# A change to a kernel

A Trainium2 kernel in raw Bass. Each change is traced through the code before it is run; then its result is given, and at the end why.

## The inputs

From the reference program:

~~~python
D_MODEL = 1024
BATCH = 1
SEQ = 256
DEPTH = 2
N_MIXERS = 3
D_PLE = 256
NORM_EPS = 1e-6
Q_BLOCK = 128
NEG_INF = -1e30
MLA_HEADS = 16
MLA_Q_RANK = 384
MLA_KV_RANK = 256
MLA_NOPE = 64
MLA_ROPE = 32
MLA_V = 64
ROPE_THETA = 10000.0
DIL_PATTERNS = ((128, 1), (512, 4), (2048, 16))
DIL_GROUPS = len(DIL_PATTERNS)
DIL_HEADS = 16
DIL_HEAD_DIM = 64
REL_BUCKETS = 32
REL_MAX_DIST = 2048
FOX_HEADS = 16
FOX_HEAD_DIM = 64
D_FF = -(-8 * D_MODEL // (3 * 256)) * 256
GRID_W = 64
CTX_LEN = 256
EPS = 1e-6
NEG_INF_2 = -1e30
DA_HEADS = 4
DA_HEAD_DIM = 64
DA_QK_WIDTH = DA_HEADS * 2 * DA_HEAD_DIM
DA_V_WIDTH = DA_HEADS * 2 * DA_HEAD_DIM
ROPE_AXIS = DA_HEAD_DIM // 2
ROPE_HALF = ROPE_AXIS // 2
SG_CHUNK = 128
SG_GROUPS = 4
SG_WIDTH = 512
SG_GROUP_DIM = SG_WIDTH // SG_GROUPS
NA_HEADS = 8
NA_HEAD_DIM = 64
NA_WIDTH = NA_HEADS * NA_HEAD_DIM
NA_ROWS_MAX = 8
NA_COLS = 16
N_BRANCH = 3
BRANCH_WIDTH = 512
OFF_KA = 0
OFF_VA = OFF_KA + DA_QK_WIDTH
OFF_KC = OFF_VA + DA_V_WIDTH
def setup_inputs(seed=0):
    out = dict(first_inputs(seed))
    for name, value in second_inputs(seed + 1).items():
        if name != "x":
            out[name + "_2"] = value
    return out
def setup_inputs(seed=0):
    import zlib
    import numpy as np
    out = dict(_drawn_inputs(seed))
    spreads = {}
    factors = {'b_ada_2': 4.078,
     'g_norm_mix_2': 8.0,
     'g_norm_ffn_2': 8.0,
     'da_lambda_2': 8.0,
     'da_subln_g_2': 8.0,
     'sg_ln_g_2': 8.0,
     'sg_ln_b_2': 8.0,
     'sg_b_2': 8.0,
     'na_rpb_2': 8.0,
     'moe_b_group_2': 8.0,
     'moe_b_router_2': 8.0,
     'g_final_2': 2.823}
    for name, (base, spread) in spreads.items():
        noise = np.random.default_rng([zlib.crc32(name.encode()), seed]).standard_normal(out[name].shape)
        drawn = base * np.exp(spread * noise) if base else spread * noise
        out[name] = jnp.asarray(drawn.astype(out[name].dtype))
    for name, factor in factors.items():
        out[name] = (out[name] * factor).astype(out[name].dtype)
    return out
~~~

## The kernel

This version passes the check below. Parts that the changes do not touch are left out, as marked.

~~~python
import math
from contextlib import ExitStack
import numpy as np
import concourse.bass as bass
from concourse import mybir
F32 = mybir.dt.float32
F32R = mybir.dt.float32r
I32 = mybir.dt.int32
U32 = mybir.dt.uint32
ALU = mybir.AluOpType
ACT = mybir.ActivationFunctionType
X = mybir.AxisListType.X
P = 128
D = 1024
KD = D // P
SEQ = 256
LT = SEQ // P
CT = 256 // P
DEPTH = 2
EPS = 1e-6
NEG = -1e30
BANK = 512
MLA_H, MLA_QR, MLA_KVR, NOPE, ROT, MLA_V = 16, 384, 256, 64, 32, 64
MLA_DK = NOPE + ROT
D_PLE = 256
D_FF = 2816
# ... lines 27 to 32 left out
OFF_KA, OFF_VA, OFF_KC, OFF_VC, OFF_QA, OFF_QC, OFF_ZB, OFF_GATE = 0, 512, 1024, 1536, 2048, 2560, 3072, 4096
# ... lines 34 to 37 left out
MAX_TILES = LT + CT
MAX_OVER = MAX_TILES * P * 2 // CAP
RING = 4
E_RING = 12
KG = 4
# ... lines 43 to 47 left out
V_NG0, V_NG2, V_QN, V_KVN, V_MIX, V_FFN, V_COND, V_SGB, V_END = 0, 16, 32, 35, 37, 53, 69, 85, 93
def constants():
# ... lines 50 to 53 left out
    col = np.arange(2 * P)
# ... lines 55 to 64 left out
    ar = (t // GRID_W).astype(np.float32)[:, None] * inv
# ... lines 66 to 89 left out
class Tally:
    def __init__(self):
        self.n = {}
    def next(self, sem, by=1):
        self.n[sem.name] = self.n.get(sem.name, 0) + by
        return self.n[sem.name]
    def now(self, sem):
        return self.n.get(sem.name, 0)
class Gemm:
    def __init__(self, w, k_tiles, chunks, tiles, split=False):
        self.w, self.k_tiles, self.chunks, self.tiles, self.split = w, k_tiles, chunks, tiles, split
        self.groups = [(k, min(KG, k_tiles - k)) for k in range(0, k_tiles, KG)]
        self.first, self.first_split, self.ends = [], [], []
def columns(c0, c1, width=BANK):
    return [(c, min(width, c1 - c)) for c in range(c0, c1, width)]
def build_program(nc, I, out):
    ctx = ExitStack()
    with ctx:
# ... lines 108 to 113 left out
        def sem(name):
            return ctx.enter_context(nc.semaphore(name))
        ring, ring_r = sb_twin("weight_ring", RING * KG * BANK)
# ... lines 117 to 120 left out
        A, A_r = sb_twin("arena", 18432)
        GT, GT_r = sb_twin("gates", 4 * D)
        C = sb("constants", C_END)
        V = sb("vectors", V_END)
        hs = sb("scaled_rows", 2 * D)
        brow = sb("broadcast_row", D)
        small = sb("small", 256)
# ... lines 128 to 133 left out
        ones = sb("ones", P)
        vrow = sb("vector_rows", 64)
        sig_row = A[:, 8192:8192 + 2 * BANK]
        pair = [ctx.enter_context(nc.psum_tensor(f"banks{2 * i}", [P, 2 * BANK], F32)) for i in range(4)]
        ps = [pair[i // 2][:, i % 2 * BANK:(i % 2 + 1) * BANK] for i in range(8)]
# ... lines 139 to 143 left out
        low_dram = nc.dram_tensor("x_low", [P, KD * MAX_TILES * P], F32R, kind="Internal").ap()
# ... lines 145 to 158 left out
        def h_tile(t):
            return H[:, t * D:(t + 1) * D]
        def y_tile(t):
            return Y[:, t * D:(t + 1) * D]
        def xT(kt, t, tiles=MAX_TILES):
# ... lines 164 to 167 left out
        def rows(n):
            return hs[:, n % 2 * D:n % 2 * D + D]
        def ar(a, n):
            return A[:, a:a + n]
        def slot(c, kn, width, memory=None):
            n = slots[c]
            place = (memory or ring, Y, A, spare, XT)[0 if n < RING else (n - RING) // 2 + 1]
            a = n * KG * BANK if n < RING else (14336 if place is A else 0) + n % 2 * KG * BANK
            return place[:, a:a + kn * width].rearrange("p (k n) -> p k n", k=kn)
        def ring_slot(n):
            return ring[:, n * KG * BANK:(n + 1) * KG * BANK].rearrange("p (k n) -> p k n", k=KG)
        def high(s, kn, width):
            b = high_place[s]
            a = b % 2 * KG * BANK
            return (highs if b < 2 else GT_r)[:, a:a + kn * width].rearrange("p (k n) -> p k n", k=kn)
# ... lines 183 to 186 left out
        w_used = sem("weights_used")
        high_ready, low_ready = sem("weights_high_ready"), sem("weights_low_ready")
        acc_ready, acc_used = sem("product_ready"), sem("product_used")
        tr_ready, tr_used = sem("transpose_ready"), sem("transpose_used")
        src_ready = sem("rows_ready")
        x_ready = sem("x_ready")
        act_req, act_rep = sem("scalar_asked"), sem("scalar_answered")
# ... lines 194 to 196 left out
        misc_ask = sem("misc_asked")
        dve_step, act_step, pool_step = sem("vector_step"), sem("scalar_step"), sem("pool_step")
# ... lines 199 to 223 left out
        ov = [{n: sem(f"over{i}_{n}") for n in ("x_in", "w_in", "xT", "xT_copied", "gate_up", "halves", "summed", "sigmoid", "gated", "y_half", "hidden",
                                               "hiddenT", "hiddenT_copied", "down", "y_copied", "y_out")}
              for i in range(DEPTH)]
        final_ready = sem("final_ready")
        result_out = sem("result_out")
        scratch_out = sem("scratch_out")
# ... lines 230 to 235 stand in the diff
        g_ukv = Gemm(I["mla_w_ukv"][0], MLA_KVR // P, columns(0, MLA_H * (NOPE + MLA_V)), LT)
        g_mla_o = Gemm(I["mla_w_o"][0], KD, columns(0, D), LT, split=True)
        g_ff_in = [Gemm(I["ffn_w_in"][i], KD, columns(0, 2 * D_FF),
                        LT, split=True) for i in range(DEPTH)]
        g_ff_out = [Gemm(I["ffn_w_out"][i], D_FF // P, columns(0, D), LT, split=True) for i in range(DEPTH)]
        g_ple_g = [Gemm(I["ple_w_gate"][i], KD, columns(0, D), LT, split=True) for i in range(DEPTH)]
        g_ple_p = [Gemm(I["ple_w_proj"][i], D_PLE // P, columns(0, D), LT) for i in range(DEPTH)]
        g_dil = Gemm(I["dil_w_qkv"][0], KD, columns(0, DIL_G * 3 * D), LT, split=True)
        g_dil_o = Gemm(I["dil_w_o"][0], KD, columns(0, D), LT, split=True)
# ... lines 245 to 249 left out
        g_gate = [[Gemm(I["w_in_2"][i], KD, columns(OFF_GATE + b * D + n * BANK, OFF_GATE + b * D + (n + 1) * BANK),
# ... lines 251 to 280 left out
        chunks, marks, split_ends = 0, Tally(), []
# ... lines 282 to 314 left out
        KAT, QAT, KCT, QCT, VA, VC, U, VV, YC = (2048 * n for n in range(9))
        YA = VV
        YT = KAT
        MERGED_SIG = VC
        XL = QCT
# ... lines 320 to 427 left out
        def _(sp):
# ... lines 429 to 442 left out
            def stream(g, n):
                col, width = g.chunks[n]
# ... lines 445 to 453 left out
            def load_gate_up(layer, e, c, waits):
                for w, name in enumerate(("moe_w_gate_2", "moe_w_up_2")):
                    for half in range(2):
                        waits(c)
                        src = I[name][layer].rearrange("e (g k p) n -> e g p k n", p=P, k=KG)
                        sp.dma_start(slot(c, KG, BANK), src[e, half]).then_inc(w_in[slots[c]], 16)
                        c += 1
                return c
            def load_down(layer, e, c, waits):
                for half in range(2):
                    waits(c)
                    src = I["moe_w_down_2"][layer].rearrange("e (k p) (g n) -> e g p k n", p=P, g=2)
                    sp.dma_start(slot(c, KG, BANK), src[e, half]).then_inc(w_in[slots[c]], 16)
# ... lines 467 to 521 left out
            sp.dma_start(V[:], I["vectors"]).then_inc(const_in, 16)
# ... lines 523 to 533 left out
            for t in range(LT):
                sp.dma_start(out[0, t * P:(t + 1) * P, :], y_tile(t)).then_inc(result_out, 16)
            sp.wait_ge(result_out, 16 * LT)
        @block.tensor
        def _(pe):
            seen, made = Tally(), Tally()
            chunk = [0]
# ... lines 541 to 546 left out
            def acc_bank():
                n = made.next(acc_ready) - 1
                if n >= 4:
                    pe.wait_ge(acc_used, n - 3)
                return ps[n % 4]
# ... lines 552 to 556 left out
            def copied():
                pe.wait_ge(tr_used, made.now(tr_ready))
            def group(g, lhs, banks, c, s, k0, kn, width):
                pe.wait_ge(high_ready, s + 1)
                wh, wl = high(s, kn, width), slot(c, kn, width, ring_r)
                for t in range(g.tiles):
                    if k0 == 0:
                        banks.append(acc_bank())
                    for k in range(kn):
                        xh, xl = lhs(k0 + k, t)
                        nc.tensor.matmul(banks[t][:, 0:width], xh, wh[:, k, :], start=k0 + k == 0, stop=False)
                        nc.tensor.matmul(banks[t][:, 0:width], xl, wh[:, k, :], start=False, stop=False)
                pe.wait_ge(low_ready, s + 1)
                for t in range(g.tiles):
# ... lines 571 to 573 left out
                    if k0 + kn == g.k_tiles:
                        last.then_inc(acc_ready, 1)
                if k0 + kn < g.k_tiles:
                    last.then_inc(w_used, 1)
            def first_chunk(g, lhs, turned):
                width = g.chunks[0][1]
                split = g.first_split[0]
                banks = [acc_bank() for _ in range(g.tiles)]
                for t in range(g.tiles):
                    for i, (k0, kn) in enumerate(g.groups):
                        pe.wait_ge(high_ready, split + i + 1)
                        pe.wait_ge(tr_used, turned[t, k0 // 4])
                        wh = high(split + i, kn, width)
                        for k in range(kn):
                            xh, xl = lhs(k0 + k, t)
                            nc.tensor.matmul(banks[t][:, 0:width], xh, wh[:, k, :], start=k0 + k == 0, stop=False)
                            nc.tensor.matmul(banks[t][:, 0:width], xl, wh[:, k, :], start=False, stop=False)
                for i, (k0, kn) in enumerate(g.groups):
                    pe.wait_ge(low_ready, split + i + 1)
                    wl = slot(chunk[0], kn, width, ring_r)
                    chunk[0] += 1
                    for t in range(g.tiles):
                        for k in range(kn):
                            last = nc.tensor.matmul(banks[t][:, 0:width], lhs(k0 + k, t)[0], wl[:, k, :],
                                                    start=False, stop=k0 + k == g.k_tiles - 1)
                        if k0 + kn == g.k_tiles:
# ... lines 600 to 630 stand in the diff
                    return
                col, width = g.chunks[n]
                banks = []
                for i, (k0, kn) in enumerate(g.groups):
                    if g.split:
                        group(g, lhs, banks, chunk[0], g.first_split[n] + i, k0, kn, width)
                        chunk[0] += 1
                        continue
                    c = next_chunk()
                    w = slot(c, kn, width)
                    for t in range(g.tiles):
# ... lines 642 to 646 left out
                        if k0 + kn == g.k_tiles:
                            last.then_inc(acc_ready, 1)
                    if k0 + kn < g.k_tiles:
                        last.then_inc(w_used, 1)
            def product(g, lhs, after=None, turned=None):
                done = []
                def behind(n):
                    if after is not None:
                        after(n, done[n])
                    if n < len(side.get(g, [])):
                        pe.wait_ge(acc_used, ada_done[0])
                        ada_done.pop(0)
                        transposes([ada_row(g, n)[:, j * P:(j + 1) * P] for j in range(4)])
                for n in range(len(g.chunks)):
                    product_chunk(g, n, lhs, turned if n == 0 else None)
                    done.append(made.now(acc_ready))
                    if n > 0:
                        behind(n - 1)
                    if n < len(side.get(g, [])):
                        ada_piece(side[g][n][0])
                        ada_done.append(made.now(acc_ready))
                    if n == 0 and g is g_dil:
                        pe.wait_ge(ada_bias_in, 16)
                        bank = tr_bank()
                        nc.tensor.transpose(bank[:, 0:DEPTH * 6 * KD], gate_rows[0:DEPTH * 6 * KD, 0:P],
                                            ident[0:DEPTH * 6 * KD, 0:DEPTH * 6 * KD]).then_inc(tr_ready, 1)
                behind(len(g.chunks) - 1)
            def ada_piece(g):
                for k0, kn in g.groups:
                    w = slot(next_chunk(), kn, BANK)
                    if k0 == 0:
                        bank = acc_bank()
                    for k in range(kn):
                        last = nc.tensor.matmul(bank[32 * k:32 * k + 32, :], cond[:, (k0 + k) * 32:(k0 + k + 1) * 32],
                                                w[:, k, :], start=k0 == 0, stop=k0 > 0)
                    last.then_inc(acc_ready if k0 > 0 else w_used, 1)
            def transposes(srcs, m=P):
                bank = tr_bank()
# ... lines 685 to 696 stand in the diff
                def after(n, done):
                    if wanted(n):
                        for t in range(tiles):
                            pe.wait_ge(acc_used, done - tiles + t + 1)
                            src = hs[:, (n * tiles + t) % 4 * BANK:((n * tiles + t) % 4 + 1) * BANK]
# ... lines 702 to 711 left out
            def x_late(kt, t):
                a = (kt * MAX_TILES + t) * P
                return XT_r[:, a:a + P], A_r[:, XL + a:XL + a + P]
            def attention(units):
                base = {s.name: made.now(s) for s in (s_ready, pT_ready, o_ready)}
                n_held = held(units)
                pe.wait_ge(acc_used, made.now(acc_ready))
                pe.wait_ge(tr_used, made.now(tr_ready))
# ... lines 720 to 768 left out
                pe.wait_ge(o_used, made.now(o_ready))
            def neighbourhood(layer):
                steps, base = na_steps(layer), na_before(layer)
                def scores(n):
                    j, t = steps[n]
                    k0, nk = na_keys(t)
                    if n >= 2:
                        done = na_max if steps[n - 2][1] < LT else na_exp
                        pe.wait_ge(done, 2 * (base + n - 2) + 2)
# ... lines 778 to 782 left out
                def turn(n, m):
                    pe.wait_ge(na_exp, 2 * (base + n) + m + 1)
                    if base + n > 0:
                        pe.wait_ge(na_copied[m], base + n)
                    for k in range(na_keys(steps[n][1])[1]):
                        last = nc.tensor.transpose(ps[4 + m][:, k * P:(k + 1) * P], na_probs(n, m)[:, k * P:(k + 1) * P],
                                                   ident)
                    last.then_inc(na_turned[m], 1)
# ... lines 791 to 811 left out
            def dilated():
                pe.wait_ge(acc_used, made.now(acc_ready))
                pe.wait_ge(tr_used, made.now(tr_ready))
# ... lines 815 to 875 left out
            def experts(layer):
                tiles = all_tiles[layer]
                pe.wait_ge(acc_used, made.now(acc_ready))
                pe.wait_ge(tr_used, made.now(tr_ready))
# ... lines 880 to 895 left out
                def gate_up(e, m, i, per_turn):
# ... lines 897 to 901 left out
                    for half in range(2):
# ... lines 903 to 907 left out
                        last.then_inc(gu_ready if m == 1 and half == 1 else w_used, 1)
# ... lines 909 to 917 left out
                def down(e, i, per_turn):
# ... lines 919 to 922 left out
                    for half in range(2):
# ... lines 924 to 927 left out
                        last.then_inc(d_ready if half == 1 else w_used, 1)
# ... lines 929 to 986 left out
            pe.wait_ge(src_ready, seen.next(src_ready))
# ... lines 988 to 994 left out
            product(g_mla_a, two_tiles)
            turn_rows(LT, MLA_QR // P)
            turn_rows(LT, MLA_KVR // P)
            copied()
            product(g_uq, lambda kt, t: XT[:, 2048 + (kt * LT + t) * P:2048 + (kt * LT + t + 1) * P])
            product(g_ukv, lambda kt, t: XT[:, 2816 + (kt * LT + t) * P:2816 + (kt * LT + t + 1) * P])
            for place in (QROW, KROW):
                pe.wait_ge(src_ready, seen.next(src_ready))
                for t in range(LT):
                    for h in range(0, MLA_H, 4):
                        row = ar(place + t * MLA_H * MLA_DK, MLA_H * MLA_DK)
# ... lines 1006 to 1012 stand in the diff
                    pe.wait_ge(acc_used, done)
                    transposes([hs[:, (n % 2 * 2 + t) * BANK + k * P:(n % 2 * 2 + t) * BANK + (k + 1) * P]
                                for k in range(2) for t in range(LT)])
                product(g_ff_in[i], two_split, turn_hidden, turned)
# ... lines 1017 to 1023 stand in the diff
            close_block(0, g_mla_o)
            turned = turn_rows(LT)
            product(g_dil, two_split, turn_chunk(LT, lambda n: n % 6 < 4), turned)
            dilated()
            close_block(1, g_dil_o)
            for i in range(DEPTH):
                tiles = all_tiles[i]
                pe.wait_ge(src_ready, seen.next(src_ready))
                a = i * ADA_W + 8 * KD
                transposes([ada[:, a:a + 4 * KD]], m=4 * KD)
                turned = turn_rows(MAX_TILES)
                product(g_kv[i], x_early, turn_chunk(MAX_TILES, lambda n: n in (0, 2)), turned)
                product(g_qz[i], x_early, turn_chunk(tiles, lambda n: n < 2))
                for t in range(tiles):
                    pe.wait_ge(src_ready, seen.next(src_ready))
                    bank = tr_bank()
                    for g in range(4):
                        last = nc.tensor.matmul(bank[:, g * P:(g + 1) * P], ar(SG_W + g * P, P),
                                                ar(VV + t * 512 + g * P, P), start=True, stop=True)
# ... lines 1043 to 1060 stand in the diff
                for t in range(tiles):
                    for g in range(2):
                        transposes([xT(4 * g + j, t) for j in range(4)])
                pe.wait_ge(src_ready, seen.next(src_ready))
                bank = tr_bank()
# ... lines 1066 to 1070 left out
                pe.wait_ge(src_ready, seen.next(src_ready))
# ... lines 1072 to 1083 left out
        def _(act):
# ... lines 1085 to 1087 left out
            def link(ins):
                steps[0] += 1
                ins.then_inc(act_step, 1)
                act.wait_ge(act_step, steps[0])
            def answer(dst, src, func, scale=1.0):
                act.wait_ge(act_req, seen.next(act_req))
                nc.scalar.activation(dst, src, func, scale=scale).then_inc(act_rep, 1)
            def roots(n):
                answer(small[:, 32:32 + n], small[:, 16:16 + n], ACT.Sqrt)
            def high_parts(g, n):
                for i, (k0, kn) in enumerate(g.groups):
                    c, s, width = g.first[n] + i, g.first_split[n] + i, g.chunks[n][1]
                    act.wait_ge(w_in[slots[c]], 16 * turns[c])
                    if high_free[s]:
                        act.wait_ge(*high_free[s])
                    nc.scalar.activation(high(s, kn, width), slot(c, kn, width), ACT.Copy).then_inc(high_ready, 1)
# ... lines 1104 to 1107 left out
            def attention(units):
# ... lines 1109 to 1117 left out
                for u, unit in enumerate(units):
# ... lines 1119 to 1121 left out
                    for m in range(len(unit.maps)):
                        c = stat(units, u, m)
                        last = nc.scalar.activation(unit.probs[:, m * BANK:m * BANK + unit.n_keys],
                                                    unit.scores[:, m * BANK:m * BANK + unit.n_keys], ACT.Exp,
                                                    bias=small[:, 64 + c:65 + c], scale=unit.scale,
                                                    accum_out=small[:, 80 + c:81 + c])
# ... lines 1128 to 1132 left out
            def neighbourhood(layer):
                steps, base = na_steps(layer), na_before(layer)
                for n, (j, t) in enumerate(steps):
                    width = na_keys(t)[1] * P
                    for m in range(2):
# ... lines 1138 to 1142 left out
                        nc.scalar.activation(probs, src, ACT.Exp, bias=small[:, 64 + c:65 + c], scale=-1.0,
                                             accum_out=small[:, 80 + c:81 + c]).then_inc(na_exp, 1)
# ... lines 1145 to 1148 left out
            def dilated():
                def exps(j, i):
                    act.wait_ge(dil_max, 4 * j + i + 1)
                    probs, c = dil_probs(j, i), dil_stat(j, i)
                    nc.scalar.activation(probs, probs, ACT.Exp, bias=small[:, 64 + c:65 + c], scale=-1.0,
                                         accum_out=small[:, 80 + c:81 + c]).then_inc(dil_exp, 1)
# ... lines 1155 to 1161 left out
                for j in range(N_PAIRS):
                    exps(j, 1)
                    left(j, 0)
                    exps(j, 2)
                    left(j, 1)
                    exps(j, 3)
                    left(j, 2)
# ... lines 1169 to 1180 stand in the diff
                    for t in range(LT):
                        a = seen.next(acc_ready)
                        act.wait_ge(acc_ready, a)
                        c = (a - 1) % 4
# ... lines 1185 to 1191 stand in the diff
                seen.next(acc_ready, 2 * LT)
                if i == 0:
                    answer(small[:, 144:160], V[:, V_COND:V_COND + 16], ACT.Sigmoid)
            answer(ar(TMP + 64, 64), ar(TMP + 64, 64), ACT.Sin)
            roots(LT)
            roots(LT)
            roots(LT)
            seen.next(acc_ready, (2 + 3 + 4) * LT)
# ... lines 1200 to 1202 left out
            roots(LT)
# ... lines 1204 to 1283 left out
        def _(pool):
            seen = Tally()
            u_base, loads = [0], [2]
            def load(dst, src):
                pool.wait_ge(misc_ask, seen.next(misc_ask))
                nc.gpsimd.dma_start(dst, src).then_inc(misc_in[loads[0] % 4], 16)
                loads[0] += 1
            def row(src, width=D, at=0):
                load(brow[:, at:at + width], src.partition_broadcast(P))
            pool.wait_ge(misc_ask, seen.next(misc_ask))
# ... lines 1294 to 1309 left out
            pool.wait_ge(misc_ask, seen.next(misc_ask))
# ... lines 1311 to 1314 left out
            def low_parts(g, only=None):
                for n, (_, width) in enumerate(g.chunks):
                    if only is not None and n not in only:
                        continue
                    for i, (k0, kn) in enumerate(g.groups):
                        c, s = g.first[n] + i, g.first_split[n] + i
                        pool.wait_ge(high_ready, s + 1)
                        nc.gpsimd.tensor_tensor(slot(c, kn, width, ring_r), slot(c, kn, width),
                                                high(s, kn, width), ALU.subtract).then_inc(low_ready, 1)
# ... lines 1324 to 1356 left out
            pool.wait_ge(misc_ask, seen.next(misc_ask))
# ... lines 1358 to 1362 left out
            for layer in range(DEPTH):
# ... lines 1364 to 1366 left out
                nc.gpsimd.dma_start(low_dram, Y_r[:, :]).then_inc(low_saved, 16)
                low_parts(g_kv[layer], [0])
                pool.wait_ge(misc_ask, seen.next(misc_ask))
# ... lines 1370 to 1383 left out
                def mask_bias(k):
                    pool.wait_ge(na_bias_in[k % 4], 64 * (layer * 2 + k // 4 + 1))
                    for m in range(2):
                        b = na_bias(k, m)[:, 0:SEQ].rearrange("p (r c) -> p r c", r=4)
                        ins = nc.gpsimd.tensor_tensor(b, C[:, C_NAMASK:C_NAMASK + GRID_W].unsqueeze(1).broadcast_to(
                            [P, 4, GRID_W]), b, ALU.subtract)
                    ins.then_inc(na_bias_ready, 1)
                for k in range(4):
                    load_bias(k)
                low_parts(g_qz[layer])
                row(I["sg_ln_g_2"][layer], 512)
                row(I["sg_ln_b_2"][layer], 512, 512)
# ... lines 1396 to 1413 stand in the diff
                for n in range(2, 6):
                    low_parts(g_gate[layer][n])
                after_turn()
                low_parts(g_out[layer])
                pool.wait_ge(route_ready, layer + 1)
                if layer == 0:
                    pool.wait_ge(zero_out, 32)
                for t in range(tiles):
                    for k in range(2):
                        c = k * MAX_TILES + t
# ... lines 1424 to 1468 left out
                for t in range(tiles):
                    if t >= 2:
                        pool.wait_ge(misc_ask, seen.next(misc_ask))
# ... lines 1472 to 1479 left out
        def _(dve):
            seen, made = Tally(), Tally()
            tt, ts, stt = nc.vector.tensor_tensor, nc.vector.tensor_scalar, nc.vector.scalar_tensor_tensor
            copy, red = nc.vector.tensor_copy, nc.vector.tensor_reduce
            def v(ins, signal=dve_step):
                ins.then_inc(signal, 1)
                dve.wait_ge(signal, made.next(signal))
# ... lines 1487 to 1489 left out
            def say(signal):
                v(nc.vector.memset(small[:, 255:256], 0.0), signal)
            def product_bank():
                n = seen.next(acc_ready)
                dve.wait_ge(acc_ready, n)
                return ps[(n - 1) % 4]
# ... lines 1496 to 1500 left out
            def loaded(n=1):
                for _ in range(n):
                    s = misc_in[loads[0] % 4]
                    dve.wait_ge(s, seen.next(s, 16))
                    loads[0] += 1
            def answered():
                dve.wait_ge(act_rep, seen.next(act_rep))
            def answered_all(n):
                dve.wait_ge(act_rep, seen.next(act_rep, n))
            def spread(col, n, width):
                return col.unsqueeze(2).broadcast_to([P, n, width])
            def square_sum(src, col, width):
                v(nc.vector.tensor_tensor_reduce(out=rows(1)[:, :width], in0=src, in1=src, scale=1.0, scalar=0.0,
                                                 op0=ALU.mult, op1=ALU.add, accum_out=small[:, col:col + 1]))
            def rstd(n, width):
                v(ts(small[:, 16:16 + n], small[:, 0:n], 1.0 / width, EPS, ALU.mult, ALU.add), act_req)
                answered()
                v(nc.vector.reciprocal(small[:, 48:48 + n], small[:, 32:32 + n]))
            def copy_turned(dst):
                bank = turned_bank()
                n = dst.shape[1]
                v(copy(dst, bank[0:dst.shape[0], 0:n * P].rearrange("p (k c) -> p k c", k=n)), tr_used)
# ... lines 1523 to 1537 stand in the diff
                    for g in range(0, k_tiles, 4):
                        n = min(4, k_tiles - g)
                        d = dst(g // 4, t, n)
                        if gain is None and split is None:
                            copy_turned(d)
                            continue
                        bank = turned_bank()[:, 0:n * P].rearrange("p (k c) -> p k c", k=n)
                        if gain is None:
                            parts(*split(g // 4, t, n)[:2], bank)
                            continue
                        x = d if split is None else split(g // 4, t, n)[2]
                        done = dve_step if split is not None else tr_used
                        if shift is None:
                            v(tt(x, bank, spread(gain(t)[:, g:g + n], n, P), ALU.mult), done)
                        for k in range(n if shift is not None else 0):
                            ins = ts(x[:, k, :], bank[:, k, :], gain(t)[:, g + k:g + k + 1],
                                     shift(t)[:, g + k:g + k + 1], ALU.mult, ALU.add)
                            if k < n - 1:
                                started(ins)
                            else:
                                v(ins, done)
                        if split is not None:
                            parts(*split(g // 4, t, n)[:2], x)
            def norm_turn(tiles, src, dst, k_tiles=KD, gain=None, shift=None, split=None):
                for t in range(tiles):
                    square_sum(src(t), t, k_tiles * P)
                rstd(tiles, k_tiles * P)
                turn(tiles, src, dst, k_tiles, True, gain, shift, split)
            def x2(g, t, n):
                return xT4(g, t, LT, n)
            def x2_parts(g, t, n):
# ... lines 1569 to 1666 left out
            def dilated():
# ... lines 1668 to 1689 left out
                def left(j, i):
# ... lines 1691 to 1693 left out
                    copy(dil_pT(i), ps[6][:, 0:3 * P]).then_inc(dil_copied["left"], 1)
# ... lines 1695 to 1717 left out
                        biased(j + 1, 3)
                    left(j, 3)
                finish(N_PAIRS - 1)
            def copy_product(g, dst):
                for n, (_, width) in enumerate(g.chunks):
# ... lines 1723 to 1744 stand in the diff
                    if n < n_pieces:
                        for t in range(LT):
                            c = seen.now(acc_ready) % 4
                            bank = product_bank()
                            dve.wait_ge(sig_ready, seen.next(sig_ready))
                            r = hs[:, (n % 2 * 2 + t) * BANK:]
                            sg = sig_row[:, c * FF_PIECE:(c + 1) * FF_PIECE]
                            v(tt(r[:, FF_PIECE:2 * FF_PIECE], bank[:, 0:FF_PIECE], sg, ALU.mult))
                            v(tt(r[:, 0:FF_PIECE], bank[:, FF_PIECE:2 * FF_PIECE], r[:, FF_PIECE:2 * FF_PIECE],
                                 ALU.mult), acc_used)
# ... lines 1755 to 1762 stand in the diff
                say(port_free)
                for n in range(2):
                    for t in range(LT):
                        bank = product_bank()
                        v(copy(ar(PSIG + (n * LT + t) * BANK, BANK), bank[:, :]), acc_used)
                        say(act_req)
                loaded()
                say(src_ready)
                if i == 0:
                    say(act_req)
# ... lines 1773 to 1936 left out
            def experts(layer):
                b = layer * NE
                def turned(e, i):
# ... lines 1940 to 1942 left out
                    copy(A[:, E_XG + e % 2 * 512:E_XG + e % 2 * 512 + 512], ps[4][:, :]).then_inc(xg_ready, 1)
# ... lines 1944 to 1965 left out
                def hidden_turned(e, i):
# ... lines 1967 to 1969 left out
                    copy(A[:, E_HT + e % 2 * 256:E_HT + e % 2 * 256 + 256], ps[5][:, 0:256]).then_inc(hTs_ready, 1)
# ... lines 1971 to 1991 left out
                with dve.If(some > 0):
                    dve.wait_ge(y_ready, b + NE)
                    with dve.Fori(0, n_over) as j:
                        dve.wait_ge(over["xT"], j + 1)
                        copy(A[:, E_XG:E_XG + 512], ps[4][:, :]).then_inc(over["xT_copied"], 1)
# ... lines 1997 to 2007 left out
                        copy(A[:, E_HT:E_HT + 256], ps[5][:, 0:256]).then_inc(over["hiddenT_copied"], 1)
# ... lines 2009 to 2011 left out
            for layer in range(DEPTH):
# ... lines 2013 to 2024 left out
                for which in range(2):
                    gain = V[:, (V_MIX, V_FFN)[which] + layer * 8:(V_MIX, V_FFN)[which] + layer * 8 + 8]
# ... lines 2027 to 2102 left out
                rstd(tiles, BANK)
                loaded(2)
                loaded()
                for t in range(tiles):
                    vt = ar(VV + t * 512, BANK)
                    v(stt(vt, vt, small[:, 48 + t:49 + t], brow[:, 0:512], ALU.mult, ALU.mult))
                    v(tt(vt, vt, brow[:, 512:1024], ALU.add), src_ready)
                for t in range(tiles):
                    bank = turned_bank()
                    sgb = V[:, V_SGB + layer * 4:V_SGB + layer * 4 + 4]
                    r = rows(0)[:, 0:BANK]
                    v(tt(r.rearrange("p (g c) -> p g c", g=4), bank[:, :].rearrange("p (g c) -> p g c", g=4),
# ... lines 2115 to 2124 stand in the diff
                rstd(4 * tiles, P)
                loaded()
                v(ts(brow[:, 0:P], brow[:, 0:P], 1.0 - lam_init, None, ALU.mult))
                for t in range(tiles):
                    for h in range(4):
                        y = ar(YA + t * 512 + h * P, P)
                        v(stt(y, y, small[:, 48 + t * 4 + h:49 + t * 4 + h], brow[:, 0:P], ALU.mult, ALU.mult))
                say(port_free)
# ... lines 2133 to 2151 stand in the diff
                        y = y_tile(t)[:, half * BANK:(half + 1) * BANK]
                        sg = ar(MERGED_SIG + t * 512, BANK)
                        if b == 0:
                            v(tt(y, bank[:, :], sg, ALU.mult), acc_used)
                        else:
                            v(tt(rows(0)[:, 0:BANK], bank[:, :], sg, ALU.mult), acc_used)
                            v(tt(y, y, rows(0)[:, 0:BANK], ALU.add))
                turn(tiles, y_tile, x4, scaled=False, split=x4_parts(A_r[:, XL:XL + 4096], ar(XL, 4096)))
                say(port_free)
                say(arena_free)
# ... lines 2162 to 2278 left out
def kernel(**inputs):
# ... lines 2280 to 2309 left out
    for name, x in arrays.items():
        x = np.ascontiguousarray(x)
        feed[f"in_{name}"] = x
        ins[name] = nc.dram_tensor(f"in_{name}", x.shape, mybir.dt.from_np(x.dtype), kind="ExternalInput").ap()
# ... lines 2314 to 2317 left out
~~~

## The check

Each version is built for the chip and then run in the instruction-level simulator with its race detector on. The run must end, and the outputs must be finite and agree with the reference within bounds. A version can fail by a data race, a semaphore race, a deadlock, NaN or inf, wrong values, a read of memory that it has not written, or a refusal by the build. The simulator fills memory that was never written with NaN and refuses most reads of bytes that still belong to an earlier tile.

## Change 1, to the kernel above

~~~diff
--- before.py
+++ after.py
@@ -230,6 +230,7 @@
         gates_in, ada_bias_in = sem("gates_in"), sem("ada_bias_in")
         low_saved, low_back = sem("x_low_saved"), sem("x_low_back")
         port_free = sem("vector_port_free")
+        sq_ready, h_ready = sem("squares_ready"), sem("hidden_ready")
         skew_out, rpb_out = sem("bias_rows_repeated"), sem("rpb_rows_repeated")
         g_mla_a = Gemm(I["mla_w_a"][0], KD, columns(0, MLA_QR + MLA_KVR + ROT), LT)
         g_uq = Gemm(I["mla_w_uq"][0], MLA_QR // P, columns(0, MLA_H * MLA_DK), LT)
@@ -600,31 +601,6 @@
                             last.then_inc(acc_ready, 1)
                     if k0 + kn < g.k_tiles:
                         last.then_inc(w_used, 1)
-            def gate_ahead(g, lhs, layer):
-                width = g.chunks[0][1]
-                split = g.first_split[0]
-                banks = [acc_bank() for _ in range(g.tiles)]
-                for i, (k0, kn) in enumerate(g.groups):
-                    pe.wait_ge(high_ready, split + i + 1)
-                    pe.wait_ge(low_ready, split + i + 1)
-                    wh, wl = high(split + i, kn, width), slot(chunk[0] + i, kn, width, ring_r)
-                    for t in range(g.tiles):
-                        for k in range(kn):
-                            xh = lhs(k0 + k, t)[0]
-                            nc.tensor.matmul(banks[t][:, 0:width], xh, wh[:, k, :], start=k0 + k == 0, stop=False)
-                            nc.tensor.matmul(banks[t][:, 0:width], xh, wl[:, k, :], start=False, stop=False)
-                pe.wait_ge(low_back, 16 * (layer + 1))
-                for i, (k0, kn) in enumerate(g.groups):
-                    wh = high(split + i, kn, width)
-                    for t in range(g.tiles):
-                        for k in range(kn):
-                            last = nc.tensor.matmul(banks[t][:, 0:width], lhs(k0 + k, t)[1], wh[:, k, :],
-                                                    start=False, stop=k0 + k == g.k_tiles - 1)
-                        if k0 + kn == g.k_tiles:
-                            last.then_inc(acc_ready, 1)
-                    if k0 + kn < g.k_tiles:
-                        last.then_inc(w_used, 1)
-                chunk[0] += len(g.groups)
             def product_chunk(g, n, lhs, turned=None):
                 if turned is not None:
                     first_chunk(g, lhs, turned)
@@ -685,12 +661,12 @@
                 for n, src in enumerate(srcs):
                     last = nc.tensor.transpose(bank[0:m, n * P:(n + 1) * P], src, ident)
                 last.then_inc(tr_ready, 1)
-            def turn_rows(tiles, k_tiles=KD):
+            def turn_rows(tiles, k_tiles=KD, src=rows):
                 turned = {}
                 for t in range(tiles):
                     pe.wait_ge(src_ready, seen.next(src_ready))
                     for k in range(0, k_tiles, 4):
-                        transposes([rows(t)[:, j * P:(j + 1) * P] for j in range(k, min(k + 4, k_tiles))])
+                        transposes([src(t)[:, j * P:(j + 1) * P] for j in range(k, min(k + 4, k_tiles))])
                         turned[t, k // 4] = made.now(tr_ready)
                 return turned
             def turn_chunk(tiles, wanted):
@@ -1006,7 +982,7 @@
                         transposes([row[:, (h + j) * MLA_DK:(h + j + 1) * MLA_DK] for j in range(4)], m=MLA_DK)
             attention(mla_units())
             def close_block(i, g_o):
-                turned = turn_rows(LT)
+                turned = turn_rows(LT, src=y_tile)
                 product(g_o, two_split, turned=turned)
                 turned = turn_rows(LT)
                 def turn_hidden(n, done):
@@ -1017,7 +993,7 @@
                 copied()
                 product(g_ff_out[i], lambda kt, t: [A_r[:, a + (kt * LT + t) * P:a + (kt * LT + t + 1) * P]
                                                      for a in (HT, HL)])
-                turned = turn_rows(LT)
+                turned = turn_rows(LT, src=h_tile)
                 product(g_ple_g[i], two_split, turned=turned)
                 pe.wait_ge(src_ready, seen.next(src_ready))
                 product(g_ple_p[i], lambda kt, t: A[:, PLE + kt * SEQ + t * P:PLE + kt * SEQ + (t + 1) * P])
@@ -1043,18 +1019,17 @@
                     last.then_inc(tr_ready, 1)
                 attention(diff_units(i))
                 neighbourhood(i)
-                gate_ahead(g_gate[i][0], x_late, i)
                 for t in range(tiles):
                     for b in range(3):
                         pe.wait_ge(src_ready, seen.next(src_ready))
                         transposes([ar((YA, U, YC)[b] + t * 512 + j * P, P) for j in range(4)])
                 copied()
+                pe.wait_ge(low_back, 16 * (i + 1))
                 for n in range(6):
                     b = n % 3
-                    if n > 0:
-                        product(g_gate[i][n], x_late)
+                    product(g_gate[i][n], x_late)
                     product(g_branch[i][n], lambda kt, t, b=b: ar(YT + ((b * 4 + kt) * MAX_TILES + t) * P, P))
-                turned = turn_rows(tiles)
+                turned = turn_rows(tiles, src=y_tile)
                 product(g_out[i], x_late, turned=turned)
                 turn_rows(tiles)
                 copied()
@@ -1169,12 +1144,33 @@
                     if j + 1 < N_PAIRS:
                         exps(j + 1, 0)
                 act.wait_ge(dil_turned["left"], 4 * N_PAIRS)
+            def square(src, col, width):
+                done = seen.now(sq_ready)
+                if done:
+                    act.wait_ge(sq_ready, done)
+                nc.scalar.activation(sig_row[:, 0:width], src, ACT.Square,
+                                     accum_out=small[:, col:col + 1]).then_inc(sq_ready, 1)
+                seen.next(sq_ready)
+            def root_table():
+                link(nc.scalar.activation(small[:, 253:254], ones[:, 0:1], ACT.Sqrt))
+            def bank_squares(g, n):
+                for t in range(LT):
+                    a = g.ends[n][-1][1] - LT + t + 1
+                    act.wait_ge(acc_ready, a)
+                    square(ps[(a - 1) % 4], n * 4 + t, BANK)
             def close_block(i, g_o):
                 all_high_parts(g_o)
+                root_table()
+                bank_squares(g_o, 0)
+                high_parts(g_ff_in[i], 0)
+                bank_squares(g_o, 1)
                 roots(LT)
-                roots(LT)
+                for t in range(LT):
+                    act.wait_ge(h_ready, seen.next(h_ready))
+                    square(h_tile(t), 8 + t, D)
+                    answer(small[:, 34 + t:35 + t], small[:, 18 + t:19 + t], ACT.Sqrt)
+                act.wait_ge(sq_ready, seen.now(sq_ready))
                 n_pieces = D_FF // FF_PIECE
-                high_parts(g_ff_in[i], 0)
                 for n in range(n_pieces):
                     if n + 1 < n_pieces:
                         high_parts(g_ff_in[i], n + 1)
@@ -1185,7 +1181,11 @@
                         nc.scalar.activation(sig_row[:, c * FF_PIECE:(c + 1) * FF_PIECE], ps[c][:, 0:FF_PIECE],
                                              ACT.Sigmoid).then_inc(sig_ready, 1)
                 all_high_parts(g_ff_out[i])
+                root_table()
+                bank_squares(g_ff_out[i], 0)
+                bank_squares(g_ff_out[i], 1)
                 roots(LT)
+                seen.next(h_ready, LT)
                 all_high_parts(g_ple_g[i])
                 for n in range(2 * LT):
                     answer(ar(PSIG + n * BANK, BANK), ar(PSIG + n * BANK, BANK), ACT.Sigmoid)
@@ -1396,18 +1396,18 @@
                 load(ar(SG_W, 512).rearrange("q (g p) -> q g p", g=4), I["sg_wt"][layer].rearrange("g q p -> q g p"))
                 for k in range(4):
                     mask_bias(k)
-                row(I["da_subln_g_2"][layer], P)
                 base = na_before(layer)
                 for k in range(4, len(biased)):
                     pool.wait_ge(na_max, 2 * (base + biased[k - 4]) + 2)
                     load_bias(k)
                     mask_bias(k)
-                low_parts(g_gate[layer][0])
                 pool.wait_ge(na_out, base + len(na_steps(layer)))
-                nc.gpsimd.dma_start(A_r[:, XL:XL + KD * MAX_TILES * P], low_dram).then_inc(low_back, 16)
                 pool.wait_ge(scratch_out, 16 * (DEPTH + DIL_G + layer + 1))
                 nc.gpsimd.dma_start(GT[:, :], gate_dram[layer].partition_broadcast(P)).then_inc(gates_in, 16)
+                nc.gpsimd.dma_start(A_r[:, XL:XL + KD * MAX_TILES * P], low_dram).then_inc(low_back, 16)
+                row(I["da_subln_g_2"][layer], P)
                 after_turn()
+                low_parts(g_gate[layer][0])
                 low_parts(g_gate[layer][1])
                 load(router_w.rearrange("p (k n) -> p k n", k=KD), I["router_w"][layer].rearrange("(k p) n -> p k n", p=P))
                 load(vrow[:, 0:36], I["router_b"][layer].partition_broadcast(P))
@@ -1523,15 +1523,17 @@
             def parts(dst, low, src):
                 v(copy(dst, src))
                 v(tt(low, src, dst, ALU.subtract), tr_used)
-            def turn(tiles, src, dst, k_tiles=KD, scaled=True, gain=None, shift=None, split=None):
+            def turn(tiles, src, dst, k_tiles=KD, scaled=True, gain=None, shift=None, split=None, root=None):
                 width = k_tiles * P
                 for step in range(tiles + 1):
                     if step < tiles:
                         r = rows(step)[:, :width]
+                        if root is not None:
+                            root(step)
                         if scaled:
                             v(ts(r, src(step), small[:, 48 + step:49 + step], None, ALU.mult), src_ready)
                         else:
-                            v(copy(r, src(step)), src_ready)
+                            say(src_ready)
                     if step == 0:
                         continue
                     t = step - 1
@@ -1723,22 +1725,34 @@
                     for t in range(g.tiles):
                         bank = product_bank()
                         v(copy(dst(n, t), bank[:, 0:width]), acc_used)
-            def residual():
+            def residual(g):
+                loaded()
+                for n in range(2):
+                    for t in range(LT):
+                        bank = product_bank()
+                        dve.wait_ge(sq_ready, seen.next(sq_ready))
+                        v(tt(y_tile(t)[:, n * BANK:(n + 1) * BANK], bank[:, :], brow[:, n * BANK:(n + 1) * BANK], ALU.mult),
+                          acc_used)
+                    if n == 0:
+                        v(ts(small[:, 16:16 + LT], small[:, 0:LT], 1.0 / D, EPS, ALU.mult, ALU.add))
+                v(stt(small[:, 16:16 + LT], small[:, 4:4 + LT], 1.0 / D, small[:, 16:16 + LT], ALU.mult, ALU.add), act_req)
+                answered()
+                v(nc.vector.reciprocal(small[:, 48:48 + LT], small[:, 32:32 + LT]))
                 for t in range(LT):
-                    square_sum(y_tile(t), t, D)
-                rstd(LT, D)
-                loaded()
-                for t in range(LT):
-                    v(stt(rows(0), y_tile(t), small[:, 48 + t:49 + t], brow[:, :], ALU.mult, ALU.mult))
-                    v(tt(h_tile(t), h_tile(t), rows(0), ALU.add))
+                    v(stt(h_tile(t), y_tile(t), small[:, 48 + t:49 + t], h_tile(t), ALU.mult, ALU.add), h_ready)
+            def root_of_squares(t):
+                dve.wait_ge(sq_ready, seen.next(sq_ready))
+                v(ts(small[:, 18 + t:19 + t], small[:, 8 + t:9 + t], 1.0 / D, EPS, ALU.mult, ALU.add), act_req)
+                answered()
+                v(nc.vector.reciprocal(small[:, 48 + t:49 + t], small[:, 34 + t:35 + t]))
             def close_block(i, g_o):
                 turn(LT, y_tile, x2, scaled=False, split=x2_parts)
                 say(port_free)
-                copy_product(g_o, lambda n, t: y_tile(t)[:, n * BANK:(n + 1) * BANK])
-                residual()
+                residual(g_o)
+                turn(LT, h_tile, x2, gain=lambda t: V[:, V_NG2 + i * 8:V_NG2 + i * 8 + 8], split=x2_parts,
+                     root=root_of_squares)
                 say(misc_ask)
                 say(misc_ask)
-                norm_turn(LT, h_tile, x2, gain=lambda t: V[:, V_NG2 + i * 8:V_NG2 + i * 8 + 8], split=x2_parts)
                 say(port_free)
                 n_pieces = D_FF // FF_PIECE
                 for n in range(n_pieces + 1):
@@ -1755,8 +1769,7 @@
                     if n > 0:
                         parts(A_r[:, HT + (n - 1) * 512:HT + n * 512], A_r[:, HL + (n - 1) * 512:HL + n * 512],
                               turned_bank()[:, :])
-                copy_product(g_ff_out[i], lambda n, t: y_tile(t)[:, n * BANK:(n + 1) * BANK])
-                residual()
+                residual(g_ff_out[i])
                 if i == 0:
                     say(misc_ask)
                 turn(LT, h_tile, x2, scaled=False, split=x2_parts)
@@ -2115,10 +2128,10 @@
                          spread(sgb, 4, P), ALU.add), tr_used)
                     ut = ar(U + t * 512, BANK)
                     v(tt(ut, ut, r, ALU.mult))
-                say(misc_ask)
                 dve.wait_ge(low_saved, 16 * (layer + 1))
                 attention(diff_units(layer))
                 neighbourhood(layer)
+                say(misc_ask)
                 for t in range(tiles):
                     for h in range(4):
                         square_sum(ar(YA + t * 512 + h * P, P), t * 4 + h, P)
@@ -2133,19 +2146,18 @@
                 say_n = 3 * tiles
                 for _ in range(say_n):
                     say(src_ready)
+                for t in range(tiles):
+                    for b in range(3):
+                        dst = ar(YT, 6144).rearrange("p (k t c) -> p k t c", k=12, t=MAX_TILES)
+                        copy_turned(dst[:, b * 4:b * 4 + 4, t, :])
+                say(misc_ask)
+                say(misc_ask)
                 for n in range(6):
                     half, b = n // 3, n % 3
                     for t in range(tiles):
                         bank = product_bank()
                         v(copy(ar(MERGED_SIG + t * 512, BANK), bank[:, :]), acc_used)
                         say(act_req)
-                    for t in range(tiles if n == 0 else 0):
-                        for k in range(3):
-                            dst = ar(YT, 6144).rearrange("p (k t c) -> p k t c", k=12, t=MAX_TILES)
-                            copy_turned(dst[:, k * 4:k * 4 + 4, t, :])
-                    if n == 0:
-                        say(misc_ask)
-                        say(misc_ask)
                     for t in range(tiles):
                         bank = product_bank()
                         answered()
~~~

### Trace

1. Hunks in order.
 - Two semaphores, `sq_ready` and `h_ready`, are added.
 - `gate_ahead` is removed. `turn_rows` gains `src=rows`. The close-block and g_out calls pass `y_tile` or `h_tile`.
 - On the tensor queue, `g_gate[i][0]` becomes an ordinary product after the transposes, with the `low_back` wait before it.
 - On the scalar queue, `square`, `root_table` and `bank_squares` write `sig_row`, small columns 0, 1, 4, 5, 8, 9 and 253, and `sq_ready`.
 - On Pool, the subln row and `low_parts(g_gate[layer][0])` move later, and the GT and XL DMAs swap.
 - On the vector queue, `turn` no longer copies unscaled rows. `residual` multiplies by the gain straight out of PSUM, `root_of_squares` is new, and `misc_ask` and the YT copies move.

2. Unscaled turns. `say(src_ready)` replaces a copy into hs, so each unscaled caller needs a matching source on the tensor side.
 - The vector queue has `turn(LT, y_tile, x2, scaled=False...)`, `turn(LT, h_tile, x2, scaled=False...)` and the merged `turn(tiles, y_tile, x4, scaled=False...)`.
 - The tensor queue has `src=y_tile` before g_o, `src=h_tile` before g_ple_g and `src=y_tile` before g_out.
 - The turn before g_ff_in is scaled and keeps `rows`. The other printed `turn_rows` calls also keep `rows`; their vector partners are mostly left out.
 - All printed pairs agree.

3. Can Y be overwritten while the tensor engine transposes it? `residual` writes y only after `turn` has taken every turned bank, and each take waits on `tr_ready`. For h, the residual writes complete through `v(..., h_ready)` before `say(src_ready)`. The merged y writes all go through `v`. The attention writers of Y are left out, but the deleted copy on the vector engine read those same bytes and needed the same completion.

4. Bank numbers in `bank_squares`. It uses `a = g.ends[n][-1][1] - LT + t + 1`. The filling of `ends` is left out. The name and use fit the acc_ready count at the end of chunk n: with E at that end and LT=2, a is E-1 then E, and `ps[(a-1)%4]` is what `product_bank` returns for the same count. The ordinary `seen` tally on the scalar queue is not touched by the absolute value.

5. Do the scalar and vector engines meet in one PSUM bank? The scalar engine squares bank (n,t) and increments `sq_ready`. The vector engine runs `dve.wait_ge(sq_ready, seen.next(sq_ready))` before its `tt`, in the same n,t order. While it reads bank 0 the scalar engine reads bank 1. The Trainium skill's PSUM page makes even two reads collide only in the same bank and quadrant. `acc_used` comes from the vector op, after the scalar read, so the tensor engine cannot refill the bank early.

6. Counts per close block.
 - `sq_ready`: scalar makes 4 (g_o) + 2 (h) + 4 (ff_out) = 10; vector takes 4 + 2 + 4 = 10.
 - `h_ready`: 2 + 2 are made. Scalar waits for 1 and 2, then skips with `seen.next(h_ready, LT)`; the next block waits for 5 and 6, which matches.
 - `act_req`: residual 1, roots 2, residual 1. Scalar has `roots(LT)`, two `answer` calls, then `roots(LT)`.

7. Small columns. Squares land in 0,1 (n=0) and 4,5 (n=1). After n=0, 16:18 = small[0:2]/D+EPS, and then the 4:6 term is added. The root goes to 32:34 and the reciprocal to 48:50. `root_of_squares` uses 8+t, 18+t, 34+t, 48+t. Column 48 is overwritten by root(0) only after both `stt` ops have completed through `v`. Each accumulator read follows a `sq_ready` wait.

8. Numbers. y = bank*gain, with rstd from the raw bank squares over 1024 columns; h += y*rstd. This equals the old norm. In `turn`, root(step) runs before the scaled write, so column 48+step is fresh.

9. `sig_row` spans A 8192 to 9216, and `square(h_tile)` writes all 1024 columns. Is anything live there? The sigmoids already wrote those columns while the split x parts and the growing HT/HL were live, so these do not overlap. Sigmoid follows `act.wait_ge(sq_ready, seen.now(sq_ready))`. For ff_out, the square waits for acc_ready, which follows `copied()`, hence the last vector read of sg. A PSIG write follows the vector engine's last `sq_ready` wait. Consecutive squares wait on the previous count.

10. Deadlock in the close block? The scalar queue puts `high_parts(g_ff_in[i], 0)` between the two bank squares. It may wait for the tensor engine to finish g_o chunks. g_o needs four banks in all and the earlier four are already released, so the tensor engine finishes without the vector engine. The same holds for ff_out with `all_high_parts` in front: 2 chunks × 2 tiles = 4 banks. `loaded()` at the start of `residual` could wait behind Pool's low parts, which also need only the scalar and tensor engines. The two `misc_ask` increments now follow `turn`, which needs only transposes and roots. Pool's order there is left out, but `turn` does not need Pool.

11. `root_table` reads `ones[:, 0:1]` and writes small 253; `link` orders repeats. Who initialises `ones` is in left-out lines, so that ordering is not visible. The operands are legal.

12. Gate part. Pool: na_out, scratch_out, GT DMA, XL DMA, then the row waits for `misc_ask`. Vector: neighbourhood, `say(misc_ask)`, squares, rstd, `loaded()`, `say(port_free)`. Pool's `after_turn` then passes and low parts of gates 0 and 1 follow. The number and order of asks are unchanged, and no printed Pool load overtakes another. The XL target 6144 to 10240 is still guarded by na_out, and the reader by `pe.wait_ge(low_back, 16 * (i + 1))`.

13. Transposes: tensor does t outer, b inner, twelve for four tiles; vector says 3*tiles first, then copies in the same order. `copied()` then passes. YT spans 0 to 6144, the finished K and Q areas. Chunk and `w_used` counts of an ordinary gate product equal those of `gate_ahead`: one `w_used` and tiles `acc_ready`.

14. Could the scalar queue form high parts of gate 1 before answering the subln roots? Gate 0 now finishes only after those roots, so that order would hang. The scalar lines are left out, and the printed lines do not show such an order.

15. GT and high places: the GT DMA follows neighbourhood, so the g_qz reads are done. Gate highs that fell into GT would have been at risk before too, since the gate loop ran after that DMA. Where they are placed is left out.

16. Weighing. No printed line gives a fault. The riskiest new access is the shared PSUM bank read by the scalar and vector engines, closed by the `sq_ready` wait before the vector `tt`. The remaining doubt is the unseen scalar order around the gates. The forecast is that it will pass.

Verdict before the run: it passes the check (chance of passing: 80 in 100).

### Result

The version passed the check. It also gave the right result on a Trainium2 chip.

## Why change 1 passed

A near version failed with a data race:

~~~text
PsumBankConflict: PSUM bank conflict (core 0): Activation READ(banks2) and the earlier DVE READ(banks2) both use PSUM bank 2, partitions 0-31, and nothing orders them: the earlier instruction is DVE instruction #263 and engine Activation is only synchronized with DVE instructions through #262.
Prior Instruction I-14868 : DVE TensorTensor wait:S[product_ready]>=19 out=[dt.float32@tokens_out_set:[[4096, 128], [1, 512]]] in=[dt.float32@banks2_set:[[1024, 128], [1, 512]], dt.float32@broadcast_row_set:[[1024, 128], [1, 512]]] op=AluOpType.mult  update:S[vector_step]++1
[cut]
~~~

From that version to this one:

~~~diff
--- before.py
+++ after.py
@@ -1731,8 +1731,7 @@
                     for t in range(LT):
                         bank = product_bank()
-                        v(tt(y_tile(t)[:, n * BANK:(n + 1) * BANK], bank[:, :], brow[:, n * BANK:(n + 1) * BANK], ALU.mult))
-                    dve.wait_ge(sq_ready, seen.next(sq_ready, LT))
-                    say(acc_used)
-                    say(acc_used)
+                        dve.wait_ge(sq_ready, seen.next(sq_ready))
+                        v(tt(y_tile(t)[:, n * BANK:(n + 1) * BANK], bank[:, :], brow[:, n * BANK:(n + 1) * BANK], ALU.mult),
+                          acc_used)
                     if n == 0:
                         v(ts(small[:, 16:16 + LT], small[:, 0:LT], 1.0 / D, EPS, ALU.mult, ALU.add))
~~~

The riskiest place is each product bank in `residual(g)`. Two engines now read it: `square(ps[(a - 1) % 4], n * 4 + t, BANK)` on the scalar engine and the `tt` with `ALU.mult` on the vector engine. Both start from the same `acc_ready` count, so that count does not order them.

What keeps them apart is `dve.wait_ge(sq_ready, seen.next(sq_ready))`, which stands before each `tt`. The square's own `.then_inc(sq_ready, 1)` meets it. `acc_used` rides on the later `tt`, so the tensor engine cannot refill the bank before either read ends.

The near version ran the `tt` first and waited for `LT` squares after both tiles. Its message names that pair: a DVE TensorTensor with `S[product_ready]>=19` and an Activation read, both in PSUM bank 2. The count agrees, since (19 - 1) % 4 = 2. Its two `say(acc_used)` came after the wait, so refilling was already guarded; only the two reads were unordered.

The deciding rule is that two engines may not read one bank and quadrant unordered. The message states it, and the Trainium skill's PSUM page says the same, reads against reads included. The near version on a chip: not run.

The trace in hindsight. Step 5 decided it: it set the scalar square against the vector `tt` in one bank, and closed the pair with the wait before the `tt` and with `acc_used` on the `tt`. The recounts in step 6 hold: 4 + 2 + 4 = 10 `sq_ready` on both sides, and `h_ready` waits of 5 and 6 in the second block.

Steps 4, 11, 14 and 15 rested on left-out lines: the filling of `ends`, the writer of `ones`, the scalar order around the gates, and the placing of the highs. Step 15's "at risk before too" was a guess, since the old `low_parts(g_gate[layer][0])` stood before the GT DMA. The simulator pass settles these for the checker; the chip run shows a right result.

To carry over. When a statistic moves to another engine that reads the same PSUM bank as the evacuating op, check that the two reads are ordered: where the statistic's read is to come first, that a wait on that read stands before the evacuating op itself, and not merely before the signal that frees the bank.
